# A change to a kernel

A Trainium2 kernel in raw Bass. Each change is traced through the code before it is run; then its result is given, and at the end why.

## The inputs

From the reference program:

~~~python
D_MODEL = 1024
BATCH = 1
SEQ = 512
DEPTH = 1
HEAD_DIM = 64
RWKV_WIDTH = D_MODEL // 2
RWKV_HEADS = RWKV_WIDTH // HEAD_DIM
DECAY_LORA = 64
ICLR_LORA = 64
RWKV_GN_EPS = 64e-5
NSA_WIDTH = D_MODEL // 4
NSA_HEADS = NSA_WIDTH // HEAD_DIM
N_BRANCH = 3
CMP_BLOCK = 32
CMP_STRIDE = 16
SEL_BLOCK = 64
SEL_TOPK = 16
WINDOW = 512
MEM_LEN = 256
MEM_WIDTH = D_MODEL // 4
MEM_HEADS = 4
MEM_HEAD_DIM = MEM_WIDTH // MEM_HEADS
MIX_WIDTH = RWKV_WIDTH + NSA_WIDTH + MEM_WIDTH
ROPE_THETA = 500000.0
ROPE_DIM = HEAD_DIM // 4
Q_BLOCK = 128
NORM_EPS = 1e-6
NEG_INF = -1e30
FORCE_SCORE = 1e4
RWKV_SIZES = (RWKV_WIDTH, RWKV_WIDTH, RWKV_WIDTH, RWKV_WIDTH, DECAY_LORA, ICLR_LORA)
NSA_SIZES = (NSA_WIDTH, NSA_WIDTH, NSA_HEADS * N_BRANCH) + (HEAD_DIM,) * 6
MEM_SIZES = (MEM_WIDTH, MEM_WIDTH)
RWKV_COLS = sum(RWKV_SIZES)
NSA_COLS = sum(NSA_SIZES)
MEM_COLS = sum(MEM_SIZES)
IN_COLS = RWKV_COLS + NSA_COLS + MEM_COLS
DEPTH_2 = 2
N_MIXERS = 2
N_HGRN_LAYERS = DEPTH_2 // 2
def setup_inputs(seed=0):
    out = dict(first_inputs(seed))
    for name, value in second_inputs(seed + 1).items():
        if name != "x":
            out[name + "_2"] = value
    return out
def setup_inputs(seed=0):
    import zlib
    import numpy as np
    out = dict(_drawn_inputs(seed))
    spreads = {}
    factors = {'rwkv_w_up': 8.0,
     'rwkv_k_k': 4.885,
     'rwkv_k_a': 3.099,
     'rwkv_ln_w': 4.143,
     'rwkv_ln_b': 8.0,
     'nsa_gate_b': 6.118,
     'nsa_out_g': 4.246,
     'mem_norm_g': 2.758,
     'mem_out_g': 4.009,
     'att_g_cq_2': 8.0,
     'att_w_iq_2': 3.383,
     'att_g_ik_2': 8.0,
     'att_b_ik_2': 8.0,
     'hgrn_lb_logits_2': 4.644,
     'hgrn_g_norm_2': 8.0}
    for name, (base, spread) in spreads.items():
        noise = np.random.default_rng([zlib.crc32(name.encode()), seed]).standard_normal(out[name].shape)
        drawn = base * np.exp(spread * noise) if base else spread * noise
        out[name] = jnp.asarray(drawn.astype(out[name].dtype))
    for name, factor in factors.items():
        out[name] = (out[name] * factor).astype(out[name].dtype)
    return out
~~~

## The kernel

This version passes the check below. Parts that the changes do not touch are left out, as marked.

~~~python
from contextlib import ExitStack
import numpy as np
import concourse.bass as bass
from concourse import mybir
F32 = mybir.dt.float32
F32R = mybir.dt.float32r
I32 = mybir.dt.int32
ALU = mybir.AluOpType
ACT = mybir.ActivationFunctionType
AX = mybir.AxisListType
P = 128
T = 512
QT = T // P
D = 1024
KT = D // P
HALVES = slice(0, 64), slice(64, P)
M = 256
HD = 64
# ... lines 19 to 22 left out
PR_R, PR_K, PR_V, PR_G, PR_WA = 0, 4, 8, 12, 16
PN_Q, PN_G, PN_C, PN_S, PN_W, PM_Q, PM_G = 17, 19, 21, 22, 23, 24, 26
# ... lines 25 to 32 left out
    at, plan = 0, {}
# ... lines 34 to 39 left out
PLAN, SLABS = stream_plan()
# ... lines 41 to 50 left out
class Ctx:
    def __init__(self, nc, ctx, aps):
        self.nc, self.ctx, self.a = nc, ctx, aps
        self.stage_sems = []
        self.bank = [ctx.enter_context(nc.psum_tensor(f"bank{i}", [P, T], F32)) for i in range(8)]
        self.ring = self.sb("ring", [P, RING, KT, P])
        self.slab_ready = [nc.alloc_semaphore(f"slab_ready{i}") for i in range(RING)]
        self.slab_cast = nc.alloc_semaphore("slab_cast")
        self.slab_split = nc.alloc_semaphore("slab_split")
        self.slab_done = nc.alloc_semaphore("slab_done")
    def sb(self, name, shape, dt=F32):
        return self.ctx.enter_context(self.nc.sbuf_tensor(name, shape, dt))
    def sem(self, name):
        self.stage_sems.append(self.nc.alloc_semaphore(name))
        return self.stage_sems[-1]
# ... lines 66 to 94 left out
    def cast_slab(self, act, n, i=0):
        act.wait_ge(self.slab_ready[n % RING], 16 * (n // RING + 1) + i * 16)
        if n >= self.held:
            act.wait_ge(self.slab_done, n - self.held + 1 + i * RING)
        act.activation(self.parts[:, self.place_of(n), 0, :, :], self.ring[:, n % RING, :, :], ACT.Copy).then_inc(self.slab_cast, 1)
    def split_slab(self, dve, n, i=0):
        dve.wait_ge(self.slab_cast, n + 1 + i * RING)
        dve.tensor_tensor(self.parts[:, self.place_of(n), 1, :, :], self.ring[:, n % RING, :, :],
                          self.parts[:, self.place_of(n), 0, :, :].bitcast(F32), ALU.subtract).then_inc(self.slab_split, 1)
# ... lines 104 to 118 left out
    for _ in range(n):
        pe.matmul(bank[:, 0:2 * P], con(c, "ident"), c.cst[:, 0:2, :], start=True, stop=True)
class TileParts:
    def __init__(self, c, tag, src, hi, lo):
        self.src, self.hi, self.lo = src, hi, lo
        self.cast, self.split = c.sem(f"{tag}_cast"), c.sem(f"{tag}_split")
    def scalar(self, act, k):
        act.activation(self.hi[:, k, :], self.src[:, k, :], ACT.Copy).then_inc(self.cast, 1)
    def vector(self, dve, k):
        dve.wait_ge(self.cast, k + 1)
        dve.tensor_tensor(self.lo[:, k, :], self.src[:, k, :], self.hi[:, k, :].bitcast(F32), ALU.subtract).then_inc(self.split, 1)
# ... lines 130 to 142 left out
def open_dense(c, parts, slab, act=None, dve=None):
# ... lines 144 to 154 left out
class Chain:
    def __init__(self, eng, sem):
        self.eng, self.sem, self.n = eng, sem, 0
    def link(self, ins):
        self.n += 1
        ins.then_inc(self.sem, 1)
        self.eng.wait_ge(self.sem, self.n)
def alloc(c):
# ... lines 163 to 165 left out
    c.cos = c.sb("cos", [P, T])
    c.sin = c.sb("sin", [P, T])
# ... lines 168 to 176 left out
    c.eps = c.sb("eps", [P, 4])
    shapes = dict(h=[P, KT, T], y=[P, KT, T], big=[P, HG_TILES, T], work=[P, 31 * T])
    with ExitStack() as plain:
        c.h, c.y, c.big, c.work = (plain.enter_context(c.nc.sbuf_tensor(n, s, F32)) for n, s in shapes.items())
# ... lines 181 to 183 left out
    c.maskf = c.big[:, 31, :]
    c.reset_in = c.nc.alloc_semaphore("reset_in")
def vec(c, name, m=0):
    j = VECS[name] + m
    return c.vecs[:, j:j + 1]
def con(c, name):
    return c.cst[:, CB[name], :]
def wk(c, at, *shape):
    n = int(np.prod(shape))
    v = c.work[:, at:at + n]
    if len(shape) == 1:
        return v
    names = "abcd"[:len(shape)]
    return v.rearrange(f"p ({' '.join(names)}) -> p {' '.join(names)}", **dict(zip(names[1:], shape[1:])))
# ... lines 198 to 203 left out
CH = 64
# ... lines 205 to 208 left out
def rwkv_rkv(c):
    return wk(c, 16 * T, 4, T)
def stage_in(c):
# ... lines 212 to 220 left out
    loaded, mem_loaded, consts, reset_in = c.sem("in_loaded"), c.sem("in_mem_loaded"), c.sem("in_consts"), c.sem("in_reset")
    squares, stats, roots, inverses = (c.sem(f"in_{n}") for n in ("squares", "stats", "roots", "inverses"))
    memh_ready, h_ready, mem_done, mem_out = (c.sem(f"in_{n}") for n in ("memh_ready", "h_ready", "mem_done", "mem_out"))
    gl_done, gl_out, scaled, omu_ready = (c.sem(f"in_{n}") for n in ("gl_done", "gl_out", "scaled", "omu_ready"))
    free = [c.sem(f"in_free{i}") for i in range(RING)]
    n_mem = PLAN["mem"]
    tables = 5
    ar, bk = rwkv_views(c)
    rkv = iclr = rwkv_rkv(c)
    n, excl, cum = (c.big[:, t:t + 4, :] for t in (17, 21, 25))
    tmp, inv = c.big[:, 29, :], c.big[:, 31, :]
    sig = [wk(c, (20 + m) * T, T) for m in range(3)] + [c.big[:, 30, :]]
    r, k, vv, wa = (c.big[:, t:t + 4, :] for t in (PR_R, PR_K, PR_V, PR_WA))
    sq_out, sums_made, root_out, inv_out, spread, n_out = (c.sem(f"rp_{x}") for x in
# ... lines 235 to 242 left out
    with nc.Block() as block:
# ... lines 244 to 337 left out
        def _(pe):
# ... lines 339 to 354 left out
            def key_spread(m):
# ... lines 356 to 359 left out
                pe.matmul(spread_banks[m % 2][:, :], con(c, "pick")[at, :], inv[at, :], start=True, stop=True,
                          tile_position=(32 * m, 0)).then_inc(spread, 1)
# ... lines 362 to 368 left out
            def bonus(m):
# ... lines 370 to 372 left out
                pe.matmul(rk_banks[m % 2][:, :], con(c, "blk"), iclr[:, m, :], start=True, stop=True).then_inc(rk_made, 1)
# ... lines 374 to 434 left out
        def _(dve):
            ch = Chain(dve, chain_s)
            dve.wait_ge(loaded, 16 * tables)
# ... lines 438 to 443 left out
            dve.wait_ge(norm.spread, 1)
# ... lines 445 to 448 left out
            def shift(i):
# ... lines 450 to 452 left out
                dve.wait_ge(scaled, i + 1)
                dve.scalar_tensor_tensor(c.big[:, t, 1:T], c.bank[i % RING][:, 0:T - 1], vec(c, "mu", t), c.big[:, t, 1:T],
                                         ALU.mult, ALU.add).then_inc(free[i % RING], 1)
            def key(m):
                dve.wait_ge(spread, m + 1)
# ... lines 458 to 475 left out
            def bonus_out(m):
                dve.wait_ge(rk_made, m + 1)
                dve.tensor_tensor(rkv[:, m, :], rk_banks[m % 2][:, :], vv[:, m, :], ALU.mult).then_inc(y_out, 1)
            for i in range(RW_HEAD):
                shift(i)
                if i == 2:
                    dve.wait_ge(roots, 1)
                    dve.reciprocal(root_m, root_m).then_inc(inverses, 1)
# ... lines 484 to 491 left out
                if i == 6:
                    dve.wait_ge(root_out, 1)
                    ch.link(dve.tensor_scalar(inv, inv, 1e-12, None, ALU.max))
                    dve.reciprocal(inv, inv).then_inc(inv_out, 1)
# ... lines 496 to 520 left out
def rwkv_levels():
    order = [(("ga", 0), ("gb", 0), ("ma", 0), ("mb", 0), ("vt", 0), ("bt", 0), ("et", 1), ("uy", 2)),
             (("p1", 0), ("x", 1), ("p1t", 0), ("xt", 1), ("sa", 2)),
             (("p2", 0), ("x2t", 1), ("p2t", 0), ("r2", 0), ("y", 2), ("st", 2)),
             (("p3t", 0), ("v1", 1), ("r3", 0), ("yt", 2)),
# ... lines 526 to 528 left out
        for names in order:
            levels.append([(n, s - lag) for n, lag in names if 0 <= s - lag < NCH and (n, s - lag) != ("st", NCH - 1)])
    return levels
DENSE_BANK = 5
# ... lines 533 to 538 stand in the diff
    flat = lambda x: x.rearrange("p a b -> p (a b)")
    gm = [flat(c.h[:, 2 * i:2 * i + 2, :]).rearrange("p (h t) -> p h t", h=8) for i in range(3)]
    w = c.h[:, 6, :]
    sv = [wk(c, 10240 + T * i, T) for i in range(3)]
    bt = [wk(c, 11776 + T * i, T) for i in range(3)]
    names = ("du", "dl", "ou", "r", "pa", "pat", "pb", "pbt", "et")
    buf = dict(zip(names, [c.big[:, i, :] for i in (*range(8), 28)]))
    u, ysb, st = (wk(c, 14336 + T * i, T) for i in range(3))
    yt = c.y[:, 0:4, :]
# ... lines 548 to 555 left out
    out_at, turn, before, held = {}, {}, {}, {}
    counts = {"dve": 0, "act": 0}
    for key in steps:
# ... lines 559 to 565 left out
        else:
            b = sum(1 for k2 in turn if k2[0] not in ("uy", "y")) % DENSE_BANK
            turn[key] = b
            before[key] = held.get(b)
# ... lines 570 to 576 stand in the diff
        e, n = out_at[key]
        eng.wait_ge(dve_out if e == "dve" else act_out, n)
    def need_made(eng, key):
        eng.wait_ge(made, made_at[key])
    def rows(ch):
        return HALVES[ch % 2]
    def heads(x, ch, h):
        return x[rows(ch), h * HD:(h + 1) * HD]
    def h8(x, ch):
        return x[rows(ch), :].rearrange("p (h t) -> p h t", h=8)
    def halves(key):
        return [bank(key)[HD * i:HD * i + HD, 0:4 * HD].rearrange("p (h t) -> p h t", h=4) for i in range(2)]
    def by_parity(x, at):
        v = x[at, :].rearrange("p (h t) -> p h t", h=8)
        return v[:, 0:8:2, :], v[:, 1:8:2, :]
# ... lines 592 to 598 stand in the diff
                for key in keys:
                    if before.get(key):
                        need(pe, *before[key])
# ... lines 602 to 634 left out
            def turned(ch):
                room(("vt", ch))
                for m in range(4):
                    at = (PR_V + m) * T + (ch - 1) * CH
                    src = c.big[:, :, :].rearrange("p a b -> p (a b)")[:, at:at + P]
# ... lines 640 to 794 left out
        def _(pool):
            mask = lambda n, at: con(c, n)[at, at].unsqueeze(1).to_broadcast([HD, 8, HD])
            b = buf
            for s in range(NCH + 2):
                if s < NCH:
# ... lines 800 to 810 left out
                    pool.tensor_tensor(h8(b["r"], s), h8(b["du"], s), mask("ident", rows(s)), ALU.add).then_inc(pool_in, 1)
# ... lines 812 to 817 left out
                        ins = pool.tensor_scalar(pcb[:, m * P:(m + 1) * P], con(c, "blk"), c.pc[:, m, s - 2:s - 1], None, ALU.mult)
                    ins.then_inc(pool_p, 1)
        @block.vector
        def _(dve):
# ... lines 822 to 831 left out
            for key in steps:
# ... lines 833 to 836 left out
                if name in ("ga", "gb"):
                    odd = name == "gb"
                    ins = dve.tensor_tensor(gm[ch % 3][:, odd:8:2, :], bank(key)[:, :].rearrange("p (h t) -> p h t", h=4),
                                            con(c, "gmask").unsqueeze(1).to_broadcast([P, 4, P]), ALU.mult)
                elif name in ("ma", "mb"):
                    odd = name == "mb"
# ... lines 843 to 859 left out
                elif name == "st":
# ... lines 861 to 863 left out
                    else:
                        need(dve, "st", ch - 1)
                        dve.tensor_tensor(st, bank(key)[:, :], st, ALU.add).then_inc(half, 1)
                        dve.wait_ge(half, ch)
# ... lines 868 to 871 left out
class Unit:
    def __init__(self, q, k, keys, mask, vals, keep=None):
        self.q, self.k, self.keys, self.mask, self.vals, self.keep = q, k, keys, mask, vals, keep
        self.parts = [(j * P, min(P, keys - j * P)) for j in range((keys + P - 1) // P)]
class Attend:
    SCORES, OUT = (0, 1, 2), (6, 7)
    WEIGHTS, TURNS = 5, 4
    TURN, SUM = 3, 4
    def __init__(self, c, tag, units, at, group, finishes, fill=None, turned=(3, 4, 5), aside=None, scale=HD ** -0.5):
        self.c, self.units, self.group, self.finishes, self.scale = c, units, group, finishes, scale
        self.fill, self.banks, self.aside = fill or {}, turned, aside
        sem = lambda n: c.sem(f"{tag}_{n}")
        self.scored, self.maxed, self.exped, self.kept = sem("scored"), sem("maxed"), sem("exped"), sem("kept")
        self.turned, self.copied = sem("turned"), sem("copied")
        self.summed, self.finished, self.chain = sem("summed"), sem("finished"), sem("chain")
        self.e = [wk(c, at + i * T, T) for i in range(self.WEIGHTS)]
        self.t = [wk(c, at + (self.WEIGHTS + i) * T, T) for i in range(self.TURNS)]
        n = len(units)
        self.low, self.den, self.inv = (wk(c, at + 9 * T, 3, 128)[:, i, 0:n] for i in range(3))
        self.kept_to = [sum(1 for u in units[:i + 1] if u.keep is not None) for i in range(n)]
        self.link = None
# ... lines 893 to 899 left out
    def tensor_turn(self, pe, n):
        c, units = self.c, self.units
# ... lines 902 to 931 left out
    def scalar_turn(self, act, n):
        units = self.units
# ... lines 934 to 947 left out
    def vector_turn(self, dve, n):
        units = self.units
        if self.link is None:
            self.link = Chain(dve, self.chain)
        ch = self.link
# ... lines 953 to 959 left out
        if 0 <= n - 1 < len(units) and units[n - 1].keep is not None:
            e = self.weights(n - 1)
            dve.wait_ge(self.exped, n)
            dve.tensor_tensor_reduce(e, e, units[n - 1].keep, 1.0, 0.0, ALU.mult, ALU.add, self.den[:, n - 1:n]).then_inc(self.kept, 1)
        if 0 <= n - self.SUM < len(units) and (n - self.SUM + 1) % self.group == 0:
            i, g = n - self.SUM, (n - self.SUM) // self.group
            self.wait_weights(dve, i)
            den, inv = (x[:, i + 1 - self.group:i + 1] for x in (self.den, self.inv))
            if units[i].keep is not None:
                ch.link(dve.tensor_scalar(den, den, 1e-30, None, ALU.max))
            ch.link(dve.reciprocal(inv, den))
            dve.wait_ge(self.summed, i + 1)
            pv = self.c.bank[self.OUT[g % 2]][:, 0:self.group * HD].rearrange("p (h d) -> p h d", d=HD)
            self.finishes[g](dve, ch, pv, inv).then_inc(self.finished, 1)
    def turns(self):
        return range(len(self.units) + self.SUM)
NC = (T - 32) // 16 + 1
def nsa_padded(c):
# ... lines 978 to 1113 stand in the diff
    y_out = c.sem("na_y_out")
    tmp = wk(c, 15616, 4, HD)
    units, finishes = [], []
    def spread(x):
        return x.unsqueeze(2).to_broadcast([P, 4, HD])
    def gated(q, b):
        def finish(dve, ch, pv, inv):
            g, dst = coef[:, (q * 3 + b) * 4:(q * 3 + b) * 4 + 4], out[:, q, 0:4, :]
            ch.link(dve.tensor_tensor(g, inv, c.gate[:, q, :].rearrange("p (h b) -> p h b", b=3)[:, :, b], ALU.mult))
            if b == 0:
                return dve.tensor_tensor(dst, pv, spread(g), ALU.mult)
# ... lines 1125 to 1127 left out
    def plain(q):
        def finish(dve, ch, pv, inv):
            return dve.tensor_tensor(out[:, q, 4:8, :], pv, spread(inv), ALU.mult)
        return finish
    for q in range(QT):
        cols, keys = slice(q * P, (q + 1) * P), (q + 1) * P
        causal = c.maskf[:, (QT - 1 - q) * P:T]
        sel, win = ((x[:, 0:keys], odd[:, i, 0:keys]) for i, x in enumerate((ks, kw)))
        units += [Unit(c.big[:, PN_Q + h // 2, cols], kc[:, h % 2, :], NC, cmask[:, 0, q, :], [vc[0:NC, :]], keep=cmask[:, 1, q, :])
                  for h in range(4)]
        units += [Unit(qr[:, h // 2, cols], sel[h % 2], keys, causal, [vs[:, j, :] for j in range(q + 1)]) for h in range(4)]
        units += [Unit(c.big[:, PM_Q + h // 2, cols], km[:, h % 2, h // 2, :], M, c.maskf[:, 0:M],
# ... lines 1140 to 1148 stand in the diff
        def _(sp):
            c.load_slabs(sp, PLAN["out"] + RING, PLAN["out"] + MIX_TILES)
        @block.tensor
        def _(pe):
            for n in at.turns():
                at.tensor_turn(pe, n)
            for q in range(QT):
                pe.wait_ge(o_sem, 4 + q)
                for m in range(4):
                    mm = pe.transpose(c.bank[q][:, m * P:(m + 1) * P],
                                      out[:, q, 2 * m:2 * m + 2, :].rearrange("p h d -> p (h d)"), con(c, "ident"))
# ... lines 1160 to 1176 stand in the diff
            dve.tensor_tensor(flat(sq), out, out, ALU.mult).then_inc(o_sem, 1)
            dve.wait_ge(o_sem, 1)
            dve.tensor_reduce(ssq, sq.rearrange("p q (h d) -> p (q h) d", d=HD), AX.X, ALU.add).then_inc(o_sem, 1)
            dve.wait_ge(root, 1)
            dve.reciprocal(ssq, ssq).then_inc(o_sem, 1)
            dve.wait_ge(o_sem, 3)
            for q in range(QT):
                dve.tensor_tensor(out[:, q, :, :], out[:, q, :, :], ssq[:, 8 * q:8 * q + 8].unsqueeze(2).to_broadcast([P, 8, HD]),
                                  ALU.mult).then_inc(o_sem, 1)
            for q in range(QT):
                dve.wait_ge(turned, q + 1)
                for m in range(4):
                    g = vec(c, "nsa_g", m) if m < 2 else vec(c, "mem_g", m - 2)
# ... lines 1190 to 1200 stand in the diff
    def turn_of(self, n):
        m, x = divmod(n - self.FIRST, self.EVERY)
        return (m, x) if 0 <= m < MIX_TILES and x < self.SPAN else None
    def tensor(self, pe, n):
        if self.turn_of(n) is None:
            return
        c = self.c
        m, x = self.turn_of(n)
        slab, last = self.slab + m // 2, 3 * self.HALF - 1
        if x == 0 and m % 2 == 0:
            c.slab_wait(pe, slab)
            if m:
# ... lines 1213 to 1218 stand in the diff
                self.y.wait(pe, k)
            w, y = c.slab_parts(slab, m % 2 * self.HALF + k), self.y.tile(k)
            mm = pe.matmul(c.bank[self.BANK][:, :], w[part // 2], y[part % 2], start=d == 0, stop=d == last, skip_group_check=True)
# ... lines 1222 to 1246 stand in the diff
            dve.tensor_tensor(c.x[:, m, :], c.x[:, m, :], c.bank[self.BANK][:, :], ALU.add)\
               .then_inc(c.slab_done if m % 2 else self.added, 1)
ALPHA = 4 ** 0.25
def wait_tile(eng, added, m):
# ... lines 1251 to 1254 left out
class Norm:
    def __init__(self, c, tag, squares, at, kind, g, b=None, eps=1):
        self.squares = squares
        self.c, self.kind, self.g, self.b, self.eps = c, kind, g, b, eps
        sem = lambda n: c.sem(f"{tag}_{n}")
        self.sq_out, self.sums, self.root, self.small = sem("sq_out"), sem("sums"), sem("root"), sem("small")
        self.spread, self.chain = sem("spread"), sem("norm_chain")
        self.x_added, self.sq_added = sem("x_added"), sem("sq_added")
        self.acc = wk(c, at * T, 2, T)
        self.st = wk(c, 0, 8, QT)
    def scalar_square(self, act, added, m):
        wait_tile(act, added, m)
        act.activation(self.squares[:, m, :], self.c.x[:, m, :], ACT.Square).then_inc(self.sq_out, 1)
    def pool(self, pool):
        for m in range(1, KT - 1):
            pool.wait_ge(self.sq_out, m + 1)
# ... lines 1271 to 1281 left out
    def tensor(self, pe, added):
# ... lines 1283 to 1299 left out
        pe.wait_ge(self.sq_out, KT)
        sums(c.bank[1], self.squares[:, KT - 1, :], False).then_inc(self.sums, 1)
        warm(c, pe, c.bank[4], 4)
        pe.wait_ge(self.small, 1)
        for j, row in enumerate((4, 5)[:2 if self.kind == "ln" else 1]):
# ... lines 1305 to 1307 left out
            mm.then_inc(self.spread, 1)
    def scalar(self, act, ahead=None):
        c, st = self.c, self.st
        act.wait_ge(self.root, 1)
        act.activation(st[:, 3, :], st[:, 2, :], ACT.Sqrt, bias=c.eps[:, self.eps:self.eps + 1]).then_inc(self.root, 1)
        if ahead:
            for n in range(PARTS):
                c.cast_slab(act, ahead + n)
    def vector(self, dve, ahead=None):
        c, st = self.c, self.st
        ch = Chain(dve, self.chain)
        dve.wait_ge(self.sums, 1)
        if self.kind == "ln":
            ch.link(dve.tensor_scalar(st[:, 0, :], c.bank[0][:, 0:QT], 1.0 / D, None, ALU.mult))
            ch.link(dve.tensor_tensor(st[:, 1, :], st[:, 0, :], st[:, 0, :], ALU.mult))
            dve.wait_ge(self.sums, 2)
            dve.scalar_tensor_tensor(st[:, 2, :], c.bank[1][:, 0:QT], 1.0 / D, st[:, 1, :], ALU.mult, ALU.subtract)\
               .then_inc(self.root, 1)
        else:
            dve.tensor_scalar(st[:, 2, :], c.bank[1][:, 0:QT], 1.0 / D, None, ALU.mult).then_inc(self.root, 1)
        dve.wait_ge(self.root, 2)
        ins = dve.reciprocal(st[:, 4, :], st[:, 3, :])
        if self.kind == "ln":
            ch.link(ins)
            ins = dve.scalar_tensor_tensor(st[:, 5, :], st[:, 0, :], -1.0, st[:, 4, :], ALU.mult, ALU.mult)
        ins.then_inc(self.small, 1)
        if ahead:
            for n in range(PARTS):
                c.split_slab(dve, ahead + n)
class Apply:
    def __init__(self, c, tag, parts=True):
        self.c, self.n, self.parts = c, c.norm, parts
        self.scaled, self.normed, self.final, self.split = (c.sem(f"{tag}_{n}") for n in ("scaled", "normed", "final", "split"))
        self.cast = c.sem(f"{tag}_x_cast")
    def vector(self, dve):
        c, n = self.c, self.n
        if n.kind == "rms":
            for k in range(KT):
                dve.scalar_tensor_tensor(c.x[:, k, :], c.x[:, k, :], vec(c, n.g[0], n.g[1] + k), c.bank[2][:, :],
                                         ALU.mult, ALU.mult).then_inc(self.normed, 1)
            return
        for k in range(KT + 1):
            if k < KT:
                dve.tensor_tensor(c.x[:, k, :], c.x[:, k, :], c.bank[2][:, :], ALU.mult).then_inc(self.scaled, 1)
            if k >= 1:
                dve.wait_ge(self.scaled, k)
                dve.tensor_tensor(c.x[:, k - 1, :], c.x[:, k - 1, :], c.bank[3][:, :], ALU.add).then_inc(self.normed, 1)
    def scalar(self, act):
        c, n = self.c, self.n
        for k in range(KT):
            act.wait_ge(self.normed, k + 1)
            if n.kind == "rms":
                act.activation(c.hr[:, k, :], c.x[:, k, :], ACT.Copy).then_inc(self.final, 1)
                continue
            affine = dict(bias=vec(c, n.b[0], n.b[1] + k), scale=vec(c, n.g[0], n.g[1] + k))
            if self.parts:
                act.activation(c.hr[:, k, :], c.x[:, k, :], ACT.Identity, **affine).then_inc(self.cast, 1)
                act.wait_ge(self.cast, k + 1)
            act.activation(c.x[:, k, :], c.x[:, k, :], ACT.Identity, **affine).then_inc(self.final, 1)
# ... lines 1367 to 1375 left out
    def wait_banks(self, pe):
        pe.wait_ge(self.normed, KT)
# ... lines 1378 to 1381 left out
def stage_project(c, tag, slab, alpha, norm, next_parts, src=None):
# ... lines 1383 to 1429 left out
def stage_out(c):
    tag, half = "out", KT // 2
    slab, slabs = PLAN["out"] + half, MIX_TILES // 2
# ... lines 1433 to 1489 left out
def stage_ffn(c, layer):
# ... lines 1491 to 1497 left out
    silu, prod = wk(c, T, 2, T), wk(c, 3 * T, 2, T)
# ... lines 1499 to 1609 left out
IH = 8
# ... lines 1611 to 1623 left out
def stage_dsa_in(c):
# ... lines 1625 to 1627 left out
    sem = lambda n: c.sem(f"di_{n}")
    loaded, tab, sins, free, chain, chain_a = sem("loaded"), sem("tab"), sem("sins"), sem("free"), sem("chain"), sem("chain_a")
    raw_out, sq_made, sq_out, root_out, normed, kin = (sem(n) for n in ("raw_out", "sq_made", "sq_out", "root_out", "normed", "kin"))
    q_made, q_out, rot_made, cosd, roped, dup, misc, wi_made = (sem(n) for n in
# ... lines 1632 to 1639 left out
    sq = wk(c, 16 * T, 3, T)
    wwi = wk(c, 19 * T, KT, IH)
    tables = ((c.cos[:, :], c.sin[:, :], "inv_q"), (cosi, sini, "inv_i"))
# ... lines 1643 to 1646 left out
    with nc.Block() as block:
# ... lines 1648 to 1762 left out
        def _(pool):
# ... lines 1764 to 1775 left out
            for n in range(UQ_TILES):
                pool.wait_ge(q_out, n + 1)
                dst = v["q"][:, n, :] if n < 8 else v["qi"][:, n - 8, :]
                pool.tensor_tensor(dst, raw[:, n % 4, :], c.cos[:, :] if n < 8 else cosi, ALU.mult).then_inc(cosd, 1)
        @block.vector
        def _(dve):
# ... lines 1782 to 1823 left out
            for n in range(UQ_TILES):
                dst = v["q"][:, n, :] if n < 8 else v["qi"][:, n - 8, :]
# ... lines 1826 to 1832 left out
def stage_dsa(c):
    nc = c.nc
    v = dsa_views(c)
    sem = lambda n: c.sem(f"ix_{n}")
    made, relu_out, taken, chain = sem("made"), sem("relu_out"), sem("taken"), sem("chain")
# ... lines 1838 to 1841 left out
    items = [(q, h) for q in late for h in range(IH)]
    out = c.h[:, :, :].rearrange("p a b -> p (a b)").rearrange("p (q h d) -> p q h d", q=QT, d=HD)
    turned = c.sem("da_o_turned")
    units, finishes = [], []
# ... lines 1846 to 1856 left out
    fill = {n: 1 if n > 16 else 2 for n in range(4, len(units))} | {3: 10, 16: 6}
    at = Attend(c, "da", units, 8 * T, 8, finishes, fill)
    with nc.Block() as block:
# ... lines 1860 to 1886 left out
        def _(dve):
# ... lines 1888 to 1902 left out
            def pick(n):
# ... lines 1904 to 1919 left out
SUB = 16
# ... lines 1921 to 1925 left out
def stage_hgrn(c):
    nc = c.nc
    n0 = PLAN["hg"]
    sem = lambda n: c.sem(f"hg_{n}")
    chain, fg_out, ln_out, k_out, diff_out, exp_out, clear, lb_s = (sem(n) for n in
        ("chain", "fg_out", "ln_out", "k_out", "diff_out", "exp_out", "clear", "lb"))
    qe_out, qc_out, ke_out, ki_out, at_out, state_out, y_out, sq_out = (sem(n) for n in
        ("qe_out", "qc_out", "ke_out", "ki_out", "at_out", "state_out", "y_out", "sq_out"))
    vt_made, kt_made, a_made, u_made, o_made, sum_made, spread, v_out, kt_out, root, small, tile_out = (sem(n) for n in
        ("vt_made", "kt_made", "a_made", "u_made", "o_made", "sum_made", "spread", "v_out", "kt_out", "root", "small", "tile_out"))
    two = lambda at: [wk(c, at + T * i, T) for i in range(2)]
    b, eb, qe, ke, qc, vt, kt, at, sq = (two(2 * T * i) for i in range(9))
# ... lines 1938 to 2298 left out
    inv = np.float32(500000.0) ** (-np.arange(half, dtype=np.float32) / np.float32(half))
    ang = positions[None, :].astype(np.float32) * inv[:, None]
    cos = np.ones((P, len(positions)), np.float32)
    sin = np.zeros((P, len(positions)), np.float32)
# ... lines 2303 to 2328 left out
    cosn, sinn = _rope(8, np.arange(T))
# ... lines 2330 to 2338 left out
        "cpos": np.tile(i["nsa_cmp_pos"][0].T, (2, 1)),
        "cw1": np.concatenate([i[n][0].reshape(32, HD, HD).transpose(1, 0, 2) for n in ("nsa_cmp_k_w1", "nsa_cmp_v_w1")]),
        "cw2k": np.tile(i["nsa_cmp_k_w2"][0], (1, 2)), "cw2v": i["nsa_cmp_v_w2"][0],
# ... lines 2342 to 2353 left out
def kernel(**inputs):
# ... lines 2355 to 2358 left out
    for name, a in pack({n: np.asarray(v) for n, v in inputs.items()}).items():
        arrays[f"in_{name}"] = np.ascontiguousarray(a)
        aps[name] = nc.dram_tensor(f"in_{name}", a.shape, mybir.dt.from_np(a.dtype), kind="ExternalInput").ap()
# ... lines 2362 to 2365 left out
~~~

## The check

Each version is built for the chip and then run in the instruction-level simulator with its race detector on. The run must end, and the outputs must be finite and agree with the reference within bounds. A version can fail by a data race, a semaphore race, a deadlock, NaN or inf, wrong values, a read of memory that it has not written, or a refusal by the build. The simulator fills memory that was never written with NaN and refuses most reads of bytes that still belong to an earlier tile.

## Change 1, to the kernel above

~~~diff
--- before.py
+++ after.py
@@ -533,6 +533,13 @@
 PAIRS = KT // 2
 def first_level(j):
     return 9 * j // 2
+def nsa_tables(c):
+    small = c.big[:, 30, :]
+    v = dict(cosn=c.cos[:, :], sinn=c.big[:, 29, :], maskf=c.maskf, cpos=small[:, 256:288], cw2k=small[0:HD, 288:416],
+             cw2v=small[0:HD, 416:480])
+    v["cw1"] = c.y[:, 4:8, :].rearrange("p a b -> p (a b)").rearrange("p (l d) -> p l d", l=32)
+    v["cmask"] = small[:, 0:2 * QT * NC].rearrange("p (a q j) -> p a q j", a=2, q=QT)
+    return v
 def stage_rwkv_chunks(c):
     nc = c.nc
     ar, bk = rwkv_views(c)
@@ -570,7 +577,7 @@
             held[b] = key
     made, dve_out, act_out, pool_in, pool_p = (c.sem(f"rc_{n}") for n in
                                                ("products_made", "vector_out", "scalar_out", "pool_split", "pool_decay"))
-    started, half = c.sem("rc_started"), c.sem("rc_state_half")
+    tables, half = c.sem("rc_tables"), c.sem("rc_state_half")
     def bank(key):
         return c.bank[turn[key]]
     def need(eng, *key):
@@ -592,7 +599,10 @@
     with nc.Block() as block:
         @block.sync
         def _(sp):
+            for name, dst in nsa_tables(c).items():
+                sp.dma_start(dst, c.a[name]).then_inc(tables, 16)
             c.load_slabs(sp, n_ns + RING, PLAN["out"] + RING)
+            sp.wait_ge(tables, 16 * len(nsa_tables(c)))
         @block.tensor
         def _(pe):
             def room(*keys):
@@ -978,136 +988,105 @@
     return wk(c, 14592, 2, 2, M), wk(c, 13568, 2, T)
 def stage_middle(c):
     nc, a = c.nc, c.a
-    yt, rkv = c.y[:, 0:4, :], rwkv_rkv(c)
-    mean_made, centred, sq_out, var_made, root_out, scaled, affine, silu, ch_s = (c.sem(f"ro_{n}") for n in
-        ("mean_made", "centred", "sq_out", "var_made", "root_out", "scaled", "affine", "silu", "chain"))
+    rkv = rwkv_rkv(c)
+    tab = nsa_tables(c)
+    cos, sin, pos, w1, w2k, w2v = (tab[n] for n in ("cosn", "sinn", "cpos", "cw1", "cw2k", "cw2v"))
     qr, ks, kw = wk(c, 0, 2, T), wk(c, 1024, T), wk(c, 1536, T)
     vs, vw = wk(c, 2048, QT, HD), wk(c, 2304, QT, HD)
-    w1, ub, pos = wk(c, 2560, 32, HD), wk(c, 4608, 32, NC), wk(c, 5632, 32)
-    w2k, w2v, hc = wk(c, 5664, P), wk(c, 5792, HD), wk(c, 12000, 2, NC)
+    ub, hc = wk(c, 4608, 32, NC), wk(c, 12000, 2, NC)
     kc, vc = wk(c, 5856, 2, NC), wk(c, 5952, HD)
     km, odd = nsa_padded(c)
     padded, x_loaded = c.sem("np_padded"), c.sem("np_x_loaded")
-    loaded, rot, cosd, sind, roped, dup, vt_made = (c.sem(f"np_{n}") for n in
-        ("loaded", "rot", "cosd", "sind", "roped", "dup", "vt_made"))
+    rot, cosd, sind, roped, dup, vt_made, vt_out = (c.sem(f"np_{n}") for n in
+        ("rot", "cosd", "sind", "roped", "dup", "vt_made", "vt_out"))
     ub_out, h_made, h_out, kv_made = (c.sem(f"np_{n}") for n in ("ub_out", "h_made", "h_out", "kv_made"))
-    pairs = [(c.big[:, PN_Q, :], qr[:, 0, :], P), (c.big[:, PN_Q + 1, :], qr[:, 1, :], P),
-             (c.big[0:HD, PN_S, :], ks[0:HD, :], HD), (c.big[0:HD, PN_W, :], kw[0:HD, :], HD)]
+    pairs = [(c.big[0:HD, PN_S, :], ks[0:HD, :], HD), (c.big[0:HD, PN_W, :], kw[0:HD, :], HD),
+             (c.big[:, PN_Q, :], qr[:, 0, :], P), (c.big[:, PN_Q + 1, :], qr[:, 1, :], P)]
     with nc.Block() as block:
         @block.sync
         def _(sp):
-            for dst, src in ((c.cos[:, :], a["cosn"]), (c.sin[:, :], a["sinn"]), (c.maskf[:, :], a["maskf"]),
-                             (pos, a["cpos"]), (w1, a["cw1"]), (w2k[0:HD, :], a["cw2k"]), (w2v[0:HD, :], a["cw2v"]),
-                             (wk(c, 6016, 2, QT, NC), a["cmask"])):
-                sp.dma_start(dst, src).then_inc(loaded, 16)
             for i in range(KT // 2):
                 sp.dma_start(c.x[:, 2 * i:2 * i + 2, :], a["xt"][:, 2 * i:2 * i + 2, :]).then_inc(x_loaded, 16)
             for i, x in enumerate((ks, kw)):
-                sp.wait_ge(roped, 3 + i)
+                sp.wait_ge(roped, 1 + i)
                 sp.dma_start(odd[HD:P, i, :], x[0:HD, :]).then_inc(dup, 16)
             sp.wait_ge(dup, 32)
             sp.wait_ge(x_loaded, 16 * (KT // 2))
         @block.tensor
         def _(pe):
-            for m in range(4):
-                pe.matmul(c.bank[m][:, :], con(c, "blk"), yt[:, m, :], start=True, stop=True).then_inc(mean_made, 1)
             for i, (src, _, n) in enumerate(pairs):
                 pe.matmul(c.bank[4 + i][0:n, :], con(c, "rot_q")[0:n, 0:n], src, start=True, stop=True).then_inc(rot, 1)
-            for m in range(4):
-                pe.wait_ge(sq_out, m + 1)
-                pe.matmul(c.bank[m][:, :], con(c, "blk"), c.h[:, m, :], start=True, stop=True).then_inc(var_made, 1)
             for i, t in enumerate((PN_S, PN_W)):
-                pe.wait_ge(sind, i + 1)
                 for q in range(QT):
-                    mm = pe.transpose(c.bank[4 + i][:, q * P:(q + 1) * P], c.big[:, t, q * P:(q + 1) * P], con(c, "ident"))
+                    mm = pe.transpose(c.bank[2 + i][:, q * P:(q + 1) * P], c.big[:, t, q * P:(q + 1) * P], con(c, "ident"))
                 mm.then_inc(vt_made, 1)
             pe.wait_ge(ub_out, 1)
-            pe.wait_ge(sind, 4)
-            for i in range(2):
-                rows = slice(HD * i, HD * i + HD)
-                for l in range(32):
-                    mm = pe.matmul(c.bank[6 + i][0:HD, 0:NC], w1[rows, l, :], ub[rows, l, :], start=l == 0, stop=l == 31)
-                mm.then_inc(h_made, 1)
+            for l in range(32):
+                for i, rows in enumerate(HALVES):
+                    mm = pe.matmul(c.bank[i][0:HD, 0:NC], w1[rows, l, :], ub[rows, l, :], start=l == 0, stop=l == 31)
+                    if l == 31:
+                        mm.then_inc(h_made, 1)
             pe.wait_ge(h_out, 2)
-            pe.matmul(c.bank[6][:, 64:64 + NC], w2k[0:HD, :], hc[0:HD, 0, :], start=True, stop=True).then_inc(kv_made, 1)
-            pe.matmul(c.bank[7][0:NC, 64:128], hc[0:HD, 1, :], w2v[0:HD, :], start=True, stop=True).then_inc(kv_made, 1)
+            pe.matmul(c.bank[0][:, 64:64 + NC], w2k, hc[0:HD, 0, :], start=True, stop=True).then_inc(kv_made, 1)
+            pe.matmul(c.bank[1][0:NC, 64:128], hc[0:HD, 1, :], w2v, start=True, stop=True).then_inc(kv_made, 1)
         @block.scalar
         def _(act):
-            for g in (*range(PR_G, PR_G + 4), PN_G, PN_G + 1, PM_G, PM_G + 1):
-                act.activation(c.big[:, g, :], c.big[:, g, :], ACT.Silu).then_inc(silu, 1)
             for m in range(4):
-                act.wait_ge(centred, m + 1)
-                act.activation(c.h[:, m, :], yt[:, m, :], ACT.Square).then_inc(sq_out, 1)
-            for m in range(4):
-                act.wait_ge(var_made, m + 1)
-                act.activation(c.h[:, 4 + m, :], c.bank[m][:, :], ACT.Sqrt, bias=c.eps[:, 2:3], scale=1.0 / HD).then_inc(root_out, 1)
-            for i, (t, v) in enumerate(((PN_S, vs), (PN_W, vw))):
+                act.activation(c.big[:, PR_V + m, :], rkv[:, m, :], ACT.Identity, bias=vec(c, "ln_b", m))
+            for i, v in enumerate((vs, vw)):
                 act.wait_ge(vt_made, i + 1)
-                act.activation(v, c.bank[4 + i][:, :].rearrange("p (q d) -> p q d", q=QT)[:, :, HD:P], ACT.Copy)
-            for m in range(4):
-                act.wait_ge(scaled, m + 1)
-                act.activation(yt[:, m, :], yt[:, m, :], ACT.Identity, bias=vec(c, "ln_b", m), scale=vec(c, "ln_w", m))\
-                   .then_inc(affine, 1)
+                act.activation(v, c.bank[2 + i][:, :].rearrange("p (q d) -> p q d", q=QT)[:, :, HD:P], ACT.Copy)
+            for g in (PR_G, PR_G + 1):
+                act.activation(c.big[:, g, :], c.big[:, g, :], ACT.Silu)
             for i in range(2):
                 act.wait_ge(h_made, i + 1)
-                act.activation(hc[0:HD, i, :], c.bank[6 + i][0:HD, 0:NC], ACT.Silu).then_inc(h_out, 1)
+                act.activation(hc[0:HD, i, :], c.bank[i][0:HD, 0:NC], ACT.Silu).then_inc(h_out, 1)
+            for g in (PR_G + 2, PR_G + 3):
+                act.activation(c.big[:, g, :], c.big[:, g, :], ACT.Silu)
             act.wait_ge(kv_made, 1)
             act.wait_ge(padded, 1)
             for i, half in enumerate(HALVES):
-                act.activation(kc[half, i, :], c.bank[6][half, 64:64 + NC], ACT.Copy)
+                act.activation(kc[half, i, :], c.bank[0][half, 64:64 + NC], ACT.Copy)
             act.wait_ge(kv_made, 2)
-            act.activation(vc[0:NC, :], c.bank[7][0:NC, 64:128], ACT.Copy)
+            act.activation(vc[0:NC, :], c.bank[1][0:NC, 64:128], ACT.Copy)
+            for g in (PN_G, PN_G + 1, PM_G, PM_G + 1):
+                act.activation(c.big[:, g, :], c.big[:, g, :], ACT.Silu)
         @block.gpsimd
         def _(pool):
             ch = Chain(pool, padded)
             ch.link(pool.memset(kc, 0.0))
+            ch.link(pool.memset(odd[0:HD, :, :], 0.0))
             for x in (ks, kw):
                 ch.link(pool.memset(x[HD:P, :], 0.0))
-            ch.link(pool.memset(odd[0:HD, :, :], 0.0))
             for i, half in enumerate(HALVES):
                 ch.link(pool.memset(km[HALVES[1 - i], i, :, :], 0.0))
                 ch.link(pool.tensor_copy(km[half, i, :, :], c.km[half, :, :]))
-            pool.wait_ge(loaded, 16 * 8)
-            for i, (src, dst, n) in enumerate(pairs):
-                pool.tensor_tensor(dst, src, c.cos[0:n, :], ALU.mult).then_inc(cosd, 1)
+        def rope_sum(dve, i):
+            _, dst, n = pairs[i]
+            dve.wait_ge(sind, i + 1)
+            dve.wait_ge(cosd, i + 1)
+            dve.tensor_tensor(dst, dst, c.big[0:n, i, :], ALU.add).then_inc(roped, 1)
         @block.vector
         def _(dve):
-            ch = Chain(dve, ch_s)
-            for m in range(4):
-                dve.wait_ge(mean_made, m + 1)
-                dve.scalar_tensor_tensor(yt[:, m, :], c.bank[m][:, :], -1.0 / HD, yt[:, m, :], ALU.mult, ALU.add)\
-                   .then_inc(centred, 1)
-            dve.wait_ge(loaded, 16 * 8)
             src = c.big[:, PN_C, :]
             for l0 in (0, 16):
                 ins = dve.tensor_tensor(ub[:, l0:l0 + 16, :], src[:, l0:l0 + 16 * NC].rearrange("p (j l) -> p l j", l=16),
                                         pos[:, l0:l0 + 16].unsqueeze(2).to_broadcast([P, 16, NC]), ALU.add)
             ins.then_inc(ub_out, 1)
-            for i, (_, dst, n) in enumerate(pairs):
-                b = c.big[0:n, i, :]
+            for i, (src, dst, n) in enumerate(pairs):
+                dve.tensor_tensor(dst, src, cos[0:n, :], ALU.mult).then_inc(cosd, 1)
                 dve.wait_ge(rot, i + 1)
-                dve.tensor_tensor(b, c.bank[4 + i][0:n, :], c.sin[0:n, :], ALU.mult).then_inc(sind, 1)
-            for i, (_, dst, n) in enumerate(pairs):
-                dve.wait_ge(sind, i + 1)
-                dve.wait_ge(cosd, i + 1)
-                dve.tensor_tensor(dst, dst, c.big[0:n, i, :], ALU.add).then_inc(roped, 1)
-            for m in range(4):
-                dve.wait_ge(root_out, m + 1)
-                dve.wait_ge(sq_out, m + 1)
-                ch.link(dve.reciprocal(c.h[:, 4 + m, :], c.h[:, 4 + m, :]))
-                dve.tensor_tensor(yt[:, m, :], yt[:, m, :], c.h[:, 4 + m, :], ALU.mult).then_inc(scaled, 1)
-            dve.wait_ge(silu, 4)
-            for m in range(4):
-                dve.wait_ge(affine, m + 1)
-                ch.link(dve.tensor_tensor(c.y[:, m, :], yt[:, m, :], rkv[:, m, :], ALU.add))
-                dve.tensor_tensor(c.y[:, m, :], c.y[:, m, :], c.big[:, PR_G + m, :], ALU.mult)
+                dve.tensor_tensor(c.big[0:n, i, :], c.bank[4 + i][0:n, :], sin[0:n, :], ALU.mult).then_inc(sind, 1)
+                if i:
+                    rope_sum(dve, i - 1)
+            rope_sum(dve, 3)
 def stage_nsa(c):
     nc, a = c.nc, c.a
     qr, ks, kw = wk(c, 0, 2, T), wk(c, 1024, T), wk(c, 1536, T)
     vs, vw = wk(c, 2048, QT, HD), wk(c, 2304, QT, HD)
     kc, vc = wk(c, 5856, 2, NC), wk(c, 5952, HD)
     km, odd = nsa_padded(c)
-    cmask = wk(c, 6016, 2, QT, NC)
+    cmask = nsa_tables(c)["cmask"]
     out = wk(c, 6272, QT, 8, HD)
     coef, ssq, o_sem, sq_sem, root, turned = wk(c, 8320, P), wk(c, 8448, QT * 8), *(c.sem(f"na_{n}") for n in
                                                                                      ("o", "sq", "root", "o_turned"))
@@ -1140,9 +1119,13 @@
                        [c.vm[:, j, h * HD:(h + 1) * HD] for j in range(2)]) for h in range(4)]
         units += [Unit(qr[:, h // 2, cols], win[h % 2], keys, causal, [vw[:, j, :] for j in range(q + 1)]) for h in range(4)]
         finishes += [gated(q, 0), gated(q, 1), plain(q), gated(q, 2)]
-    head = OutHead(c)
-    fill = {n: 12 if n == 0 else 1 for n in range(len(units)) if n == 0 or head.turn_of(n + Attend.TURN) is None}
-    at = Attend(c, "na", units, 8576, 4, finishes, fill, (3, 4), head.tensor)
+    groups = GroupNorm(c)
+    head = OutHead(c, groups)
+    def aside(pe, n):
+        groups.tensor(pe, n)
+        head.tensor(pe, n)
+    fill = {n: 6 if n == 0 else 1 for n in range(len(units)) if n + Attend.TURN not in (8, 9, 10, 11) and head.turn_of(n + Attend.TURN) is None}
+    at = Attend(c, "na", units, 8576, 4, finishes, fill, (3, 4), aside)
     sq = wk(c, 8576, QT, 8 * HD)
     with nc.Block() as block:
         @block.sync
@@ -1160,17 +1143,17 @@
                 mm.then_inc(turned, 1)
         @block.scalar
         def _(act):
-            head.scalar(act, None)
             for n in at.turns():
                 at.scalar_turn(act, n)
+                groups.scalar(act, n)
                 head.scalar(act, n)
             act.wait_ge(o_sem, 2)
             act.activation(ssq, ssq, ACT.Sqrt, bias=c.eps[:, 0:1], scale=1.0 / HD).then_inc(root, 1)
         @block.vector
         def _(dve):
-            head.vector(dve, None)
             for n in at.turns():
                 at.vector_turn(dve, n)
+                groups.vector(dve, n)
                 head.vector(dve, n)
             dve.wait_ge(at.finished, len(finishes))
             flat = lambda x: x.rearrange("p q (h d) -> p q h d", d=HD)
@@ -1190,11 +1173,70 @@
                     gate = (PN_G if m < 2 else PM_G - 2) + m
                     dve.scalar_tensor_tensor(c.y[:, 4 + m, q * P:(q + 1) * P], c.bank[q][:, m * P:(m + 1) * P], g,
                                              c.big[:, gate, q * P:(q + 1) * P], ALU.mult, ALU.mult)
+class GroupNorm:
+    BANK, SPREAD = 5, 8
+    def __init__(self, c):
+        self.c = c
+        self.y, self.rkv = c.y[:, 0:4, :], c.big[:, PR_V:PR_V + 4, :]
+        self.sq, self.inv = c.h[:, 4:8, :], c.big[:, PR_K, :]
+        sem = lambda n: c.sem(f"gn_{n}")
+        self.mean_made, self.centred, self.sq_out, self.var_made = sem("mean_made"), sem("centred"), sem("sq_out"), sem("var_made")
+        self.root_out, self.inv_out, self.spread, self.normed = sem("root_out"), sem("inv_out"), sem("spread"), sem("normed")
+        self.done, self.chain = sem("done"), sem("chain")
+        self.link = None
+    def tensor(self, pe, n):
+        c, b = self.c, self.c.bank[self.BANK]
+        if n < 4:
+            if n:
+                pe.wait_ge(self.centred, n)
+            pe.matmul(b[:, :], con(c, "blk"), self.y[:, n, :], start=True, stop=True).then_inc(self.mean_made, 1)
+        elif n == 5:
+            pe.wait_ge(self.centred, 4)
+            for m in range(4):
+                pe.wait_ge(self.sq_out, m + 1)
+                mm = pe.matmul(b[32 * m:32 * m + 32, :], con(c, "blk")[:, 0:P:4], self.sq[:, m, :], start=True, stop=True)
+            mm.then_inc(self.var_made, 1)
+        elif 0 <= n - self.SPREAD < 4:
+            m = n - self.SPREAD
+            pe.wait_ge(self.inv_out, 2)
+            if m:
+                pe.wait_ge(self.normed, m)
+            rows = slice(32 * m, 32 * m + 32)
+            pe.matmul(b[:, :], con(c, "pick")[rows, :], self.inv[rows, :], start=True, stop=True,
+                      tile_position=(32 * m, 0)).then_inc(self.spread, 1)
+    def scalar(self, act, n):
+        c = self.c
+        if 1 <= n <= 4:
+            act.wait_ge(self.centred, n)
+            act.activation(self.sq[:, n - 1, :], self.y[:, n - 1, :], ACT.Square).then_inc(self.sq_out, 1)
+        elif n == 6:
+            act.wait_ge(self.var_made, 1)
+            act.activation(self.inv, c.bank[self.BANK][:, :], ACT.Sqrt, bias=c.eps[:, 2:3], scale=1.0 / HD).then_inc(self.root_out, 1)
+    def vector(self, dve, n):
+        c, b = self.c, self.c.bank[self.BANK]
+        if self.link is None:
+            self.link = Chain(dve, self.chain)
+        ch = self.link
+        if n < 4:
+            dve.wait_ge(self.mean_made, n + 1)
+            dve.scalar_tensor_tensor(self.y[:, n, :], b[:, :], -1.0 / HD, self.y[:, n, :], ALU.mult, ALU.add).then_inc(self.centred, 1)
+        elif n in (6, 7):
+            dve.wait_ge(self.root_out, 1)
+            half = self.inv[:, M * (n - 6):M * (n - 5)]
+            dve.reciprocal(half, half).then_inc(self.inv_out, 1)
+        elif 0 <= n - self.SPREAD < 4:
+            m = n - self.SPREAD
+            y = self.y[:, m, :]
+            dve.wait_ge(self.spread, m + 1)
+            dve.tensor_tensor(y, y, b[:, :], ALU.mult).then_inc(self.normed, 1)
+            dve.wait_ge(self.normed, m + 1)
+            ch.link(dve.scalar_tensor_tensor(y, y, vec(c, "ln_w", m), self.rkv[:, m, :], ALU.mult, ALU.add))
+            dve.tensor_tensor(y, y, c.big[:, PR_G + m, :], ALU.mult).then_inc(self.done, 1)
 class OutHead:
-    FIRST, EVERY, SPAN, HALF = 2, 8, 6, KT // 2
+    FIRST, EVERY, SPAN, HALF = 12, 7, 6, KT // 2
     BANK = 5
-    def __init__(self, c):
-        self.c, self.slab = c, PLAN["out"]
+    def __init__(self, c, groups):
+        self.c, self.slab, self.groups = c, PLAN["out"], groups
         c.place_parts(0, c.bigr)
         self.y = TileParts(c, "oh_y", c.y, c.hr, c.yr)
         self.made, self.added = c.sem("oh_made"), c.sem("oh_added")
@@ -1213,6 +1255,8 @@
                 c.slab_done_wait(pe, slab - 1)
         elif x == 0:
             pe.wait_ge(self.added, m // 2 + 1)
+        if x == 0 and m == 0:
+            pe.wait_ge(self.groups.normed, 4)
         for d in (2 * x, 2 * x + 1):
             k, part = divmod(d, 3)
             if m == 0 and part == 0:
@@ -1222,25 +1266,17 @@
         if d == last:
             mm.then_inc(self.made, 1)
     def scalar(self, act, n):
-        if n is None:
-            self.c.cast_slab(act, self.slab)
-            for k in range(2):
-                self.y.scalar(act, k)
-        elif n in (0, 1):
-            self.y.scalar(act, n + 2)
-        elif n in (4, 20, 36):
-            self.c.cast_slab(act, self.slab + 1 + n // 16)
+        if 9 <= n < 13:
+            act.wait_ge(self.groups.done, n - 8)
+            self.y.scalar(act, n - 9)
+        if n in (8, 14, 27, 41):
+            self.c.cast_slab(act, self.slab + (8, 14, 27, 41).index(n))
     def vector(self, dve, n):
         c = self.c
-        if n is None:
-            c.split_slab(dve, self.slab)
-            for k in range(2):
-                self.y.vector(dve, k)
-            return
-        if n in (0, 1):
-            self.y.vector(dve, n + 2)
-        elif n in (5, 21, 37):
-            c.split_slab(dve, self.slab + 1 + n // 16)
+        if 10 <= n < 14:
+            self.y.vector(dve, n - 10)
+        if n in (9, 15, 28, 42):
+            c.split_slab(dve, self.slab + (9, 15, 28, 42).index(n))
         m, x = divmod(n - self.FIRST - self.SPAN, self.EVERY)
         if 0 <= m < MIX_TILES and x == 0:
             dve.wait_ge(self.made, m + 1)
~~~

### Trace

1. Hunks in order.
 - `nsa_tables(c)`: eight views. They are `c.cos`, `c.big` tile 29, `c.maskf` (tile 31), slices of tile 30 (cmask, cpos, cw2k, cw2v), and cw1 in `c.y[:, 4:8, :]`.
 - `stage_rwkv_chunks`: sem `started` becomes `tables`; sync gains eight DMAs and a final wait.
 - `stage_middle`: group norm and table loads leave; rope pairs are reordered; rope products move to vector; banks move to 0/1 (compression), 2/3 (value transposes), 4..7 (rotation); scalar writes `rkv + ln_b` to tiles 8..11.
 - `stage_nsa`: cmask from tile 30; `GroupNorm` and `OutHead` share `aside`; fills change.
 - `GroupNorm`: bank 5, `c.y[0:4]`, `c.h[4:8]`, tile 4, ten semaphores.
 - `OutHead`: FIRST 12, EVERY 7; casts at 8, 14, 27, 41, splits one turn later; y parts at 9..12 and 10..13.

2. Table shapes. NC = (512-32)/16+1 = 31, so cmask takes 2*4*31 = 248 columns, cpos 256..287, cw2k 288..415, cw2v 416..479, all inside 512. cw1 is 32*64 = 2048 = four tiles. The views are disjoint, and the DRAM shapes match (`cpos` [128,32], `cw1` [128,32,64], `cw2k` [64,128]).

3. Are the tables landed before use? Eight DMAs add 16 each to `tables`, and `sp.wait_ge(tables, 16 * len(nsa_tables(c)))` waits for 128, the full total. The Trainium skill's DMA page says only the full count means that all data landed; this wait asks for exactly that. The next block then starts after sync ends, as the older `x_loaded` wait in the middle stage relies on.

4. Do the destinations collide with the chunk stage? Printed buffers there include `c.h` 0..6, `c.big` 0..7 and 28, `c.y[:, 0:4, :]`, and work; projection results fill tiles 17..27. Tiles 29..31 were scratch of the earlier `stage_in`. `rwkv_views` and lines 548 to 555 are left out, so a hidden user of `c.y[4:8]`, tiles 29..31 or `c.cos` cannot be excluded; nothing printed shows one. Hidden uses of `started` likewise cannot be seen.

5. Middle, PE. Rotations write banks 4..7 for PN_S, PN_W, PN_Q, PN_Q+1. Transposes write banks 2 and 3. Compression alternates bank 0 (rows 0..63) and bank 1 (rows 64..127) over l. Do two interleaved open groups clear each other? The PSUM page makes a zero region one bank by the written quadrants; the banks differ, and so the row tiles of these two groups do not share a bank. The later kv matmuls reuse banks 0 and 1 after `h_out` 2, when scalar has read both. Scalar reads bank 0 after `kv_made` 1 while PE writes bank 1.

6. Middle, vector. i=0: ks = PN_S*cos (cosd 1), wait rot 1, tile 0 = bank4*sin (sind 1). i=1: the same for kw with bank 5, then `rope_sum(0)` waits sind 1, cosd 1, giving roped 1. i=3 ends with sums 2 and 3. Sync's `wait_ge(roped, 1 + i)` now matches ks = 1, kw = 2. Each product has one PSUM input at most. Pool clears ks/kw rows 64..127 and odd rows 0..63, while vector and DMA write the other halves.

7. Does the rkv term survive? Old: (y*ln_w + ln_b + rkv)*gate. New: scalar puts rkv + ln_b into tiles 8..11, then `y * ln_w + self.rkv`, then the gate. The algebra is the same. The attention weights overwrite work near 8576, but the copy is in `c.big`. The four PR_G gates and the four others are all still given Silu.

8. GroupNorm turns 0..3. PE n=0 puts the mean into bank 5; vector waits `mean_made` 1, centres y[0], centred 1. PE n=1 waits centred 1 before bank 5 is rewritten; n=3 waits 3. Scalar n=1 squares y[0] after centred 1; n=4 squares y[3] after centred 4. No bank 5 overlap.

9. Turns 5..7. PE waits centred 4 and sq_out 1..4, writing 32-row strips at 0, 32, 64, 96 of bank 5. `blk[:, 0:P:4]` has 32 columns, 16 per head, so each strip has two heads. Does a later `start=True` erase an earlier strip? Regions are per quadrant, so no. Scalar n=6 waits var_made 1 and writes tile 4 with eps and 1/64. Vector n=6 and n=7 invert columns 0..255 and 256..511, inv_out 1 and 2. Strip output at 96 without `tile_position`: the skill allows output starts at 0/32/64/96.

10. Turns 8..11. PE n=8 waits inv_out 2, so the scalar read of bank 5 is over. It spreads rows 0..31, spread 1; vector multiplies, normed 1, waits it, links the multiply-add, then done 1. PE n=9 waits normed 1; n=11 waits normed 3. Row tiles in one bank are thereby separated. The spread form matches the printed `key_spread`, with `pick` and `tile_position=(32 * m, 0)`; that `pick` fits the 16-per-head layout rests on left-out constants.

11. Bank 5 handover: PE n=12 waits `groups.normed` 4, so vector's last read is over. Do fills touch bank 5? Previously n=0 filled at turn 3, between OutHead's x=1 and x=2 in the same bank, in the passing code; a start=True fill there would have spoiled the sum. So fills use another bank.

12. y parts. Scalar n=9 waits done 1 (vector turn 8); n=12 waits done 4 (turn 11). Vector splits tile k at turn 10+k. PE turn 12 needs split 1, 13 needs 2, 15 needs 3, 16 needs 4; the last is from vector turn 13. hi goes to `c.hr` 0..3, squares are `c.h` 4..7: disjoint.

13. Do the waits form a cycle? PE at n waits only for other engines' turns up to n-1; scalar 6 needs PE 5; vector 6 needs scalar 6, whose attention part needs vector's earlier attention part and PE 6. None closes.

14. Length. Units = 4*16 = 64, turns = 0..67. m=7 occupies PE turns 61..66 and its add comes at 12+6+49 = 67, the last turn: it just fits. m=1 starts at 19, after the add of m=0 at 18. m=2 starts at 26, slab 0 done at 25. Whether `tensor_turn` calls the aside on every turn (0, 1, 64..66 are new) stands in left-out lines.

15. Slab parts against tiles 4 and 8..15. A place is 2048 floats, four tiles. The cast at 8 is made while tile 4 lives until PE turn 11. If the first slab's place is tiles 0..3, it is disjoint. `place_of` and `held` are left out, so this cannot be shown. The cast at 14 comes after scalar's own wait for done 4 at turn 12, which orders the last reads of tile 4, rkv and gates. Casts 27 and 41 follow slab completions at 25 and 39, so even two places would not block.

16. Weighing: no printed line gives a race, cycle or wrong value. The riskiest access is the first slab cast at turn 8 into `c.bigr` beside `inv` in tile 4; the place-0 layout implied by `place_parts(0, c.bigr)` closes it only in part. For bank 5 the deciding line is `pe.wait_ge(self.groups.normed, 4)`. A pass is expected, with hidden aliasing in the chunk stage as the remaining risk.

Verdict before the run: it passes the check (chance of passing: 75 in 100).

### Result

The version passed the check. It also gave the right result on a Trainium2 chip.

## Why change 1 passed

A near version failed with a data race:

~~~text
PsumBankConflict: PSUM bank conflict (core 0): DVE READ(bank5) and the earlier PE WRITE(bank5) both use PSUM bank 5, partitions 0-31, and nothing orders them: the earlier instruction is PE instruction #2359 and engine DVE is only synchronized with PE instructions through #2348.
Prior Instruction I-4492 :  PE Matmult out=[dt.float32@bank5_set:[[512, 128], [1, 512]]] in=[dt.float32r@h_parts_set:[[4096, 128], [1, 512]], dt.float32r@big_parts_set+1024:[[16384, 128], [1, 128]]] start_tensor_calc=False stop_tensor_calc=False tile_size=(128, 128) tile_position=(0, 0) 
[cut]
~~~

From that version to this one:

~~~diff
--- before.py
+++ after.py
@@ -1033,5 +1033,5 @@
         def _(act):
             for m in range(4):
-                act.activation(rkv[:, m, :], rkv[:, m, :], ACT.Identity, bias=vec(c, "ln_b", m))
+                act.activation(c.big[:, PR_V + m, :], rkv[:, m, :], ACT.Identity, bias=vec(c, "ln_b", m))
             for i, v in enumerate((vs, vw)):
                 act.wait_ge(vt_made, i + 1)
@@ -1178,6 +1178,6 @@
     def __init__(self, c):
         self.c = c
-        self.y, self.rkv = c.y[:, 0:4, :], rwkv_rkv(c)
-        self.sq, self.inv = c.h[:, 4:8, :], c.big[:, 8, :]
+        self.y, self.rkv = c.y[:, 0:4, :], c.big[:, PR_V:PR_V + 4, :]
+        self.sq, self.inv = c.h[:, 4:8, :], c.big[:, PR_K, :]
         sem = lambda n: c.sem(f"gn_{n}")
         self.mean_made, self.centred, self.sq_out, self.var_made = sem("mean_made"), sem("centred"), sem("sq_out"), sem("var_made")
@@ -1256,4 +1256,6 @@
         elif x == 0:
             pe.wait_ge(self.added, m // 2 + 1)
+        if x == 0 and m == 0:
+            pe.wait_ge(self.groups.normed, 4)
         for d in (2 * x, 2 * x + 1):
             k, part = divmod(d, 3)
~~~

The change puts `GroupNorm` and `OutHead` on the same PSUM bank, `BANK = 5`. The hardest point is the handover from turn 11 to turn 12: vector still multiplies by bank 5 for m = 3 when PE starts the first output tile there. `pe.wait_ge(self.groups.normed, 4)` closes it, since that vector multiply itself raises `normed` to 4.

The near version lacks this wait. There PE's first wait on vector's y parts is split 1, which vector gives at turn 10, before its turn 11 read. Split 2, given after that read, is first needed at d = 3. So d = 0, 1 and 2 are unordered with the read. The message fits d = 2: `start_tensor_calc=False`, the first tile of `h_parts`, and `big_parts_set+1024`, the low half of a 2048-float slab. "PE instructions through #2348" is likely a turn 11 matmul that vector waits for.

The deciding rule is in the message and in the Trainium skill's PSUM page: a PE write and a vector read of one bank and quadrant must be ordered.

The near version also kept `rkv` in work at 8192 to 10239, which the attention weights from 8576 overlap. Its run stopped at the bank conflict, before any output was compared, so that second fault was not reported; the copy into `c.big` avoids it.

The trace in hindsight. The forecast was right. Step 11 decided it: "PE n=12 waits `groups.normed` 4, so vector's last read is over", the very line the near version lacks. Step 7 also caught the overlap near 8576. Steps 4, 10, 11, 14 and 15 leaned on left-out lines: hidden users of the table tiles, the `pick` layout, the bank of the fills, whether `tensor_turn` calls the aside on every turn, and `place_of`. The pass, with the correct chip result, settles these for this version. The message's `+1024` also supports step 15's placing of the first slab in tiles 0 to 3, clear of tile 4. Step 16 ranked that cast as riskiest, while the near version failed at the bank 5 handover.

To carry over. When two pieces of work are made to share a PSUM bank in turn, check that the new writer waits for the last read of the old one, not for a data operand that happens to be produced one turn earlier.
